# A change to a kernel

A Trainium2 kernel in Tile. Each change is traced through the code before it is run; then its result is given, and at the end why.

## The inputs

From the reference program:

~~~python
D_MODEL = 1024
BATCH = 1
SEQ = 512
DEPTH = 1
SSM_WIDTH = 512
SSM_GROUP = 16
SSM_GROUPS = SSM_WIDTH // SSM_GROUP
SSM_STATE = 64
NSA_HEADS = 8
NSA_KV_HEADS = 2
NSA_REP = NSA_HEADS // NSA_KV_HEADS
HEAD_DIM = 64
NSA_WIDTH = NSA_HEADS * HEAD_DIM
KV_WIDTH = NSA_KV_HEADS * HEAD_DIM
CMP_BLOCK = 32
CMP_STRIDE = 16
CMP_HIDDEN = 128
SEL_BLOCK = 64
N_SELECT = 16
WINDOW = 512
Q_BLOCK = 128
N_BRANCH = 2
D_FF = 2816
CONV_WIDTH = 3
PLE_DIM = 256
EPS = 1e-6
NEG = -1e30
FORCE_BONUS = 100.0
OFF_SSM = 0
OFF_Q = OFF_SSM + SSM_WIDTH
OFF_KV = OFF_Q + NSA_WIDTH
OFF_NSA_GATE = OFF_KV + 6 * KV_WIDTH
OFF_MERGE = OFF_NSA_GATE + 3 * NSA_HEADS
IN_WIDTH = OFF_MERGE + N_BRANCH * D_MODEL
kernel_name = 'hybrid_s5_nsa_convffn_ple'
~~~

The reference program's inputs, by name, type and shape:

~~~text
x: float32 [1, 512, 1024]
p: float32 [1, 1, 512, 256]
g_mix: float32 [1, 1024]
w_in: float32 [1, 1024, 3864]
ssm_a_re: float32 [1, 32, 64]
ssm_a_im: float32 [1, 32, 64]
ssm_log_dt: float32 [1, 32]
ssm_b_re: float32 [1, 32, 64, 16]
ssm_b_im: float32 [1, 32, 64, 16]
ssm_c_re: float32 [1, 32, 16, 64]
ssm_c_im: float32 [1, 32, 16, 64]
ssm_d: float32 [1, 512]
ssm_w_glu: float32 [1, 512, 512]
cmp_pe_k: float32 [1, 32, 64]
cmp_pe_v: float32 [1, 32, 64]
cmp_wk1: float32 [1, 2048, 128]
cmp_wk2: float32 [1, 128, 64]
cmp_wv1: float32 [1, 2048, 128]
cmp_wv2: float32 [1, 128, 64]
w_br_ssm: float32 [1, 512, 1024]
w_br_nsa: float32 [1, 512, 1024]
w_out: float32 [1, 1024, 1024]
g_ffn: float32 [1, 1024]
w_up: float32 [1, 1024, 5632]
conv_w: float32 [1, 3, 5632]
conv_b: float32 [1, 5632]
w_down: float32 [1, 2816, 1024]
g_ple: float32 [1, 1024]
w_ple_gate: float32 [1, 1024, 1024]
w_ple_proj: float32 [1, 256, 1024]
g_final: float32 [1024]
~~~

## The kernel

This version passes the check below. Parts that the changes do not touch are left out, as marked.

~~~python
import math
from contextlib import ExitStack
import concourse.bass as bass
import concourse.tile as tile
from concourse import mybir
from concourse._compat import with_exitstack
from concourse.masks import make_identity
F32 = mybir.dt.float32
F32R = mybir.dt.float32r
I32 = mybir.dt.int32
AF = mybir.ActivationFunctionType
ALU = mybir.AluOpType
AX = mybir.AxisListType
PSUM = bass.MemoryType.PSUM
MUL, ADD, SUB = ALU.mult, ALU.add, ALU.subtract
P = 128
T = 512
NQ = T // P
D = 1024
KD = D // P
H = 8
HD = 64
NCMP = 32
SSMW = 512
NPAIR = 16
L = 4
NCH = T // L
HC = NCH // 2
# ... lines 29 to 39 stand in the diff
@with_exitstack
def hybrid_kernel(ctx: ExitStack, tc: tile.TileContext, A, out):
    nc = tc.nc
    V, G, S, PE = nc.vector, nc.gpsimd, nc.scalar, nc.tensor
    def dr(name, off, ap):
        t = A[name]
        return bass.AP(tensor=t.tensor, offset=t.offset + off, ap=ap)
    def tt(o, a, b, op, e=V):
        e.tensor_tensor(o, a, b, op=op)
    def ts(o, a, s1, s2=None, op0=MUL, op1=None, e=V):
        if op1 is None:
            e.tensor_scalar(o, a, s1, None, op0=op0)
        else:
            e.tensor_scalar(o, a, s1, s2, op0=op0, op1=op1)
    def stt(o, a, s, b, op0, op1, e=V):
        e.scalar_tensor_tensor(o, a, s, b, op0=op0, op1=op1)
    gtmp = {}
    def stg(o, a, s, b, op0, op1):
        k = len(o.shape) > 2
        if k not in gtmp:
            gtmp[k] = pP.tile([P, 8, NPAIR] if k else [P, NPAIR], F32, name=f"gt{k}")
        ts(gtmp[k], a, s, None, op0, None, G)
        tt(o, gtmp[k], b, op1, G)
    def copy(o, a):
        S.activation(o, a, AF.Copy)
    def split(hi, lo, src, e=V):
        copy(hi, src)
        tt(lo, src, hi, SUB, e)
    def mm3(ps, lh, ll, rh, rl, start, stop):
        PE.matmul(ps, lh, rh, start=start, stop=False)
        PE.matmul(ps, lh, rl, start=False, stop=False)
        PE.matmul(ps, ll, rh, start=False, stop=stop)
    def pool(name, bufs=1, side=None, space=None):
        kw = {"name": name, "bufs": bufs, "reuse_waits": "tile"}
# ... lines 74 to 78 left out
    cp = ctx.enter_context(pool("const"))
    pn = ctx.enter_context(pool("norm"))
    pw = ctx.enter_context(pool("weights", 2))
    psp = ctx.enter_context(pool("psum", 1, space=PSUM))
    BANKS = {"acc": 2, "s": 2, "t": 2, "o": 2}
    def bank(tag, name):
        return psp.tile([P, 512], F32, tag=tag, name=name, bufs=BANKS[tag])
    def slot(p, tag, shape, dt, name):
        return p.tile(shape, dt, tag=tag, name=name, bufs=1)
    pud = ctx.enter_context(pool("bounce", space=bass.MemoryType.DRAM))
    ident = cp.tile([P, P], F32, name="ident")
    make_identity(nc, ident)
    def small(tag, n=1, bufs=4):
        return cp.tile([P, n], F32, name=tag, tag=tag, bufs=bufs)
    STEP_B = (math.sqrt(D) / 2) ** (1 / 3)
    STEP_A = (STEP_B * 3 / 8) ** (1 / 5)
    FIRST = float(0x5F3759DF - 2 ** 31 + round(math.log2(STEP_A) * 2 ** 23))
    def rstd_of(ss, ss2=None, n=1):
        v, y, t = (small(f"r{c}{n}", n) for c in "vyt")
        ts(v, ss, 0.0 if ss2 is None else ss2, D * EPS, ADD, ADD)
        ts(y.bitcast(I32), v.bitcast(I32), -0.5, FIRST, MUL, ADD)
        for last_ in range(2):
            if n == 1:
                stt(t, y, v, y, MUL, MUL)
            else:
                tt(t, y, y, MUL)
                tt(t, t, v, MUL)
            if last_:
                stt(y, t, 3 * STEP_B ** 2, y, SUB, MUL)
            else:
                stt(t, t, -10 / 3 * STEP_A ** 2, t, ADD, MUL)
                stt(y, t, 5 * STEP_A ** 4, y, ADD, MUL)
        return y
    def gvec(name, p):
        g = p.tile([P, D], F32, name="g_" + name)
        nc.sync.dma_start(g, dr(name, 0, [[0, P], [1, D]]))
        return g
    def halves(t):
        return [t[:, i * 512:i * 512 + 512] for i in range(2)]
    def scaled(dst, src, r):
        for i, (o, x) in enumerate(zip(dst, src)):
            if i:
                S.activation(o, x, AF.Copy, scale=r)
            else:
                ts(o, x, r)
    def norm(dst, src):
        ss = small("ss", 2)
        for i, x in enumerate(halves(src)):
            S.activation(pw.tile([P, 512], F32, name="sq", tag="mg"), x, AF.Square, accum_out=ss[:, i:i + 1])
        scaled(halves(dst), halves(src), rstd_of(ss[:, 0:1], ss[:, 1:2]))
    def to_t(xs, qt, gain, dst, banks=range(4), tags="tttt"):
        n, w = 4 // len(xs), len(xs) * P
        for b in banks:
            ps = bank(tags[b], "nt")
            for k in range(n):
                for j, x in enumerate(xs):
                    c = (n * b + k) * P
                    PE.transpose(ps[:, k * w + j * P:k * w + (j + 1) * P], x[:, c % x.shape[1]:c % x.shape[1] + P], ident)
            parts = [(n * b + k, ps[:, k * w:k * w + w], gains[:, gain, n * b + k:n * b + k + 1]) for k in range(n)]
            for k, x, g in parts:
                S.activation(dst(0, k, qt, w), x, AF.Copy, scale=g)
            for k, x, g in parts:
                stt(dst(1, k, qt, w), x, g, dst(0, k, qt, w), MUL, SUB)
    def last(engine):
        return next(i for i in reversed(nc.cur_bb.bb.instructions) if i.engine == engine)
    turn = [0]
    def either():
        turn[0] ^= 1
        return ("acc", "o")[turn[0]]
    def wraw(name, ld, row0, c0, kt, c, raw=None):
# ... lines 149 to 155 stand in the diff
            raw = wraw(name, ld, row0, c0, kt, c)
        if keep is None:
            hi = pw.tile([P, kt * c], F32R, name="wh", tag="wh").rearrange("p (k c) -> p k c", k=kt)
            lo = pw.tile([P, kt * c], F32R, name="wl", tag="wl").rearrange("p (k c) -> p k c", k=kt)
        else:
            hi, lo = keep
        split(hi, lo, raw, e)
        return hi, lo
    def proj(c0, e=V, w=None):
        hi, lo = w or wload("w_in", INW, 0, c0, KD, P, e)
        ps = bank("acc", "pj")
        for k in range(KD):
            mm3(ps, hi[:, k], lo[:, k], n1h[:, k], n1l[:, k], k == 0, k == KD - 1)
        return ps
    n1h = slot(pn, "nh", [P, KD, T], F32R, "n1h")
    n1l = slot(pn, "nl", [P, KD, T], F32R, "n1l")
    sA = ExitStack()
    pa = sA.enter_context(pool("attn_in"))
    sY = ExitStack()
    py = sY.enter_context(pool("ssm_out", 1, "right"))
    sS = ExitStack()
    pS = sS.enter_context(pool("ssm", 1, "right"))
# ... lines 178 to 240 stand in the diff
    def v_passes(qt, passes):
        if qt not in vps:
            vps[qt] = bank(either(), "vps")
        for n in passes:
            nn, x = ((n1h, 0), (n1l, 0), (n1h, 1))[n]
            for k in range(KD):
                PE.matmul(vps[qt][:, :280], nn[:, k, qt * P:(qt + 1) * P], WV[:, x, k], start=n + k == 0,
                          stop=n == 2 and k == KD - 1)
    def v_out(qt):
        ps = vps[qt]
        vv = VV[:, qt].rearrange("p b g x d -> p (b g) x d")
        split(vv[:, :, 0], vv[:, :, 1], ps[:, 0:256].rearrange("p (a d) -> p a d", d=HD))
# ... lines 253 to 277 stand in the diff
            uw.append([pw.tile([P, KD * P], F32R, name=n, tag=n).rearrange("p (k c) -> p k c", k=KD)
                       for n in ("wh", "wl")])
            copy(uw[ct][0], uraw[ct])
        else:
            tt(uw[ct][1], uraw[ct], uw[ct][0], SUB)
    pjb, pjo, pjs = {}, {}, []
    def embedded(i, qt, passes=range(3)):
        if (i, qt) not in pjb:
            pjb[i, qt] = bank(either(), "pje")
        for n in passes:
            for k in range(2):
                PE.matmul(pjb[i, qt], pT[int(n == 1)][:, k, qt * P:(qt + 1) * P], wp[i][:, int(n == 2), k], start=n + k == 0,
                          stop=n + k == 3)
    def embedded_out(i, qt):
        n = 4 * i + qt
        if n == 0:
            pjs.append(slot(pa, "v4", [P, 2, 512], F32, "pjs0"))
            pjs.append(wv0[:, 1].rearrange("p (k a) b -> p k (a b)", k=2))
        elif n == 4:
            t = slot(pS, "Uc", [P, 4, 512], F32, "pjs2")
            pjs.extend((t[:, :2], t[:, 2:]))
# ... lines 299 to 388 stand in the diff
    behind = ExitStack()
    behind.enter_context(tc.issue_after(trig_at))
    aim = prm[:, 1]
    def st(name, shape=(P, NPAIR), dt=F32, tag=None):
        return pP.tile(list(shape), dt, name=name, tag=tag or name)
    def exp_of(dst, x, tag, e):
        mul = stg if e is G else stt
        xc, n, r, q = (st(f"{tag}{c}") for c in "xnrq")
        sc = st(f"{tag}s", dt=I32)
        ts(xc, x, -87.0, 88.0, ALU.max, ALU.min, e=e)
        ts(n, xc, math.log2(math.e), MAGIC, MUL, ADD, e=e)
        ts(n, n, MAGIC, None, SUB, e=e)
        mul(r, n, -0.693359375, xc, MUL, ADD)
        mul(r, n, 2.12194440054690583e-4, r, MUL, ADD)
        ts(q, r, 1.0 / 5040, e=e)
        for f in (720, 120, 24, 6, 2, 1):
            mul(q, q, 1.0 / f, r, ADD, MUL)
        ts(sc, n, 127.0, 8388608.0, ADD, MUL, e=e)
        mul(dst, q, 1.0, sc.bitcast(F32), ADD, MUL)
    lre, dt, lr, rho, th = (st(n) for n in ("lre", "dt", "lr", "rho", "th"))
    ts(lre, prm[:, 0], -1e-4, None, ALU.min, e=G)
    exp_of(dt, prm[:, 2], "e0", G)
    tt(lr, lre, dt, MUL, e=G)
    tt(th, aim, dt, MUL, e=G)
    C0 = 2 * math.pi / 4096
    c1 = math.floor(C0 * 2 ** 18) / 2 ** 18
    c2 = math.floor((C0 - c1) * 2 ** 29) / 2 ** 29
    c3 = C0 - c1 - c2
    kk, fl, rd = st("kk"), st("fl"), st("rd")
    ts(kk, th, 1.0 / C0, MAGIC, MUL, ADD, e=G)
    ts(kk, kk, MAGIC, None, SUB, e=G)
# ... lines 420 to 422 left out
    ts(fl, fl, 1 / (2 * math.pi), e=G)
    ts(rd, kk, 1 / 4096.0, MAGIC, MUL, ADD, e=G)
    ts(rd, rd, MAGIC, None, SUB, e=G)
# ... lines 426 to 428 left out
    for i, m in enumerate(MS):
        G.memset(mt[:, i:i + 1], m)
    sh8 = (P, 8, NPAIR)
    exp_of(rho, lr, "e1", G)
    mtb = mt[:, :, None].to_broadcast(list(sh8))
    ang, aq, az, asn, acs, at = (st(n, sh8) for n in ("ang", "aq", "az", "asn", "acs", "at"))
    tt(ang, kk[:, None, :].to_broadcast(list(sh8)), mtb, MUL)
    ts(aq, ang, 1 / 4096.0, MAGIC, MUL, ADD)
    ts(aq, aq, MAGIC, None, SUB)
    stt(ang, ang, 1 / 4096.0, aq, MUL, SUB)
    tt(at, fl[:, None, :].to_broadcast(list(sh8)), mtb, MUL)
    tt(ang, ang, at, ADD)
    ts(aq, ang, 4.0, MAGIC, MUL, ADD)
    ts(aq, aq, MAGIC, None, SUB)
# ... lines 443 to 445 left out
    ts(asn, az, 1 / 362880.0)
    for f in (-5040.0, 120.0, -6.0):
        stt(asn, asn, 1 / f, az, ADD, MUL)
    stt(asn, asn, 1.0, ang, ADD, MUL)
    ts(acs, az, -1 / 3628800.0)
    for f in (40320.0, -720.0, 24.0, -2.0):
        stt(acs, acs, 1 / f, az, ADD, MUL)
    ts(acs, acs, 1.0, None, ADD)
    qc, qs = (st(n, sh8) for n in ("qc", "qs"))
    stt(qc, aq, -1.0, aq, MUL, ALU.max)
    ts(qs, qc, -1.0, 2.0, MUL, ADD)
    tt(qs, qs, aq, MUL)
    ts(qc, qc, -1.0, 1.0, MUL, ADD)
    tt(COS, acs, qc, MUL)
    tt(at, asn, qs, MUL)
    tt(COS, COS, at, SUB)
# ... lines 462 to 469 left out
    for n, a, b in ((2, 1, 1), (3, 2, 1), (4, 2, 2)):
        tt(PR[:, :, n], PR[:, :, a], PR[:, :, b], MUL)
        tt(pt, PI[:, :, a], PI[:, :, b], MUL)
        tt(PR[:, :, n], PR[:, :, n], pt, SUB)
# ... lines 474 to 479 left out
    ts(nr, PR[:, :, 1], -1.0, None, ADD)
# ... lines 481 to 483 left out
    V.reciprocal(den, den)
    tt(kr, nr, lre, MUL)
    tt(pt, PI[:, :, 1], aim, MUL)
    tt(kr, kr, pt, ADD)
    tt(kr, kr, den, MUL)
    tt(ki, PI[:, :, 1], lre, MUL)
    tt(pt, nr, aim, MUL)
    tt(ki, ki, pt, SUB)
    tt(ki, ki, den, MUL)
    shb = [P, NPAIR, 16]
    bt = st("bt", shb)
    krb, kib = kr[:, :, None].to_broadcast(shb), ki[:, :, None].to_broadcast(shb)
    tt(bb[:, 0], braw[:, 0], krb, MUL)
    tt(bt, braw[:, 1], kib, MUL)
    tt(bb[:, 0], bb[:, 0], bt, SUB)
# ... lines 499 to 521 stand in the diff
    def rotate(dst, src, n, lv, tmp, e):
        sh = [P, NPAIR, n]
        cR = COS[:, 1 + lv, :, None].to_broadcast(sh)
        sR = SIN[:, 1 + lv, :, None].to_broadcast(sh)
        tt(tmp[0], src[1], sR, MUL, e)
        tt(tmp[1], src[0], sR, MUL, e)
        tt(dst[0], src[0], cR, MUL, e)
        tt(dst[1], src[1], cR, MUL, e)
        tt(dst[0], dst[0], tmp[0], SUB, e)
        tt(dst[1], dst[1], tmp[1], ADD, e)
    MID = HC // 2
    tab = [slot(pS, f"tab{i}", [P, NPAIR, HC], F32, f"tab{i}") for i in range(2)]
    tabm = [st(f"tabm{i}", (P, NPAIR, MID // 2)) for i in range(2)]
    G.memset(tab[0][:, :, MID:MID + 1], 1.0)
    G.memset(tab[1][:, :, MID:MID + 1], 0.0)
# ... lines 537 to 540 left out
    for t, c, sign in zip(tab, (COS, SIN), (1.0, -1.0)):
        S.activation(t[:, :, 0], c[:, 6], AF.Copy, scale=sign)
        x = t[:, :, HC - 1:HC]
        S.activation(t[:, :, 1:MID], bass.AP(tensor=x.tensor, offset=x.offset, ap=[*x.ap[:2], [-1, MID - 1]]),
                     AF.Copy, scale=sign)
    behind.close()
    tab_at = last(mybir.EngineType.Pool)
    sP.close()
    with tc.issue_after(tab_at):
        maskb = pa.tile([P, T], F32, name="maskb")
        G.memset(maskb, 0.0)
        G.affine_select(out=maskb, in_=maskb, pattern=[[-1, T]], compare_op=ALU.is_ge, fill=NEG, base=384,
                        channel_multiplier=1)
        maskc = pa.tile([P, NQ, NCMP], F32, name="maskc")
        G.memset(maskc, 0.0)
        G.affine_select(out=maskc, in_=maskc, pattern=[[P, NQ], [-16, NCMP]], compare_op=ALU.is_ge, fill=NEG, base=-31,
                        channel_multiplier=1)
        rowok = pa.tile([P, 1], F32, name="rowok")
        G.memset(rowok, 1.0)
        G.affine_select(out=rowok, in_=rowok, pattern=[[0, 1]], compare_op=ALU.is_ge, fill=0.0, base=-31,
                        channel_multiplier=1)
        blk = pa.tile([P, 4], F32, name="blk")
        G.memset(blk, 1.0)
        G.affine_select(out=blk, in_=blk, pattern=[[-32, 4]], compare_op=ALU.is_ge, fill=0.0, base=0, channel_multiplier=1)
        G.affine_select(out=blk, in_=blk, pattern=[[32, 4]], compare_op=ALU.is_ge, fill=0.0, base=31, channel_multiplier=-1)
    ud = pud.tile([4, P, L, NCH], F32, name="ud")
    Uc = slot(pS, "Uc", [P, NPAIR, NCH], F32, "Uc")
    for ct in range(4):
        un = pw.tile([P, L, NCH], F32, name="un", tag="mg")
        copy(un, proj(ct * P, w=uw[ct] if ct < 2 else None).rearrange("p (c j) -> p j c", j=L))
# ... lines 571 to 590 left out
    def ssm_quarter(q):
# ... lines 592 to 596 left out
        halves = [slice(64 * g, 64 * g + 64) for g in range(2)]
        tb, sb = (t[:, None, pq].to_broadcast([P, 2, 4, HC]) for t in tab)
        def powers(dsts, n, m, p0, p1, b0, b1, ops, e):
            sh = [P, 4, n, 16]
            a0, a1 = (p[:, pq, :n, None].to_broadcast(sh) for p in (p0, p1))
            c0, c1 = (b[:, pq, None, :].to_broadcast(sh) for b in (b0, b1))
# ... lines 603 to 634 left out
        tt(rr[1], f4[1], rr[1], SUB)
        tps = bank("t", "tps")
        S.activation(tps.rearrange("p (a b) -> p a b", a=4), ident[:, None].to_broadcast([P, 4, P]), AF.Copy, scale=0.0)
        for b in range(4):
            for z, x, s0, s1 in ((Zr, Xr, True, False), (Zi, Xi, False, True)):
                for n in range(L):
                    PE.matmul(tps[32 * n:32 * n + 32, b * P + 32 * (L - 1 - n):(b + 1) * P],
# ... lines 642 to 644 left out
        copy(tz, tps.rearrange("p (a b) -> p a b", a=4))
        dec = pM.tile([P, 4, HC], F32, name="dec", tag="dec")
        copy(dec, rho4[:, pq, None].to_broadcast([P, 4, HC]))
        G.memset(dec[:, :, 0:1], 0.0)
        dq = dec.rearrange(flat)
        for h in range(2):
            if h:
                c4 = [pM.tile([P, 4], F32, name=f"c4{i}", tag=f"c4{i}") for i in range(4)]
                for i, (x, y) in enumerate(((0, 0), (1, 1), (0, 1), (1, 0))):
                    tt(c4[i], rr[x][:, 0, :, HC - 1], RC[y][:, pq], MUL)
                for i, op in enumerate((ADD, SUB, ADD, ADD)):
                    x = rr[i // 2][:, 1, :, 0]
                    tt(x, x, c4[i], op)
            for i in range(2):
                x = rr[i][:, h].rearrange(flat)
                V.tensor_tensor_scan(x, dq, x, 0.0, op0=MUL, op1=ADD)
        h = [mh(f"f{i}") for i in range(2)]
        so = [t[:, :, 1:].rearrange("p a (h c) -> p h a c", h=2) for t in SR]
        for f, w in zip(h, rr):
            tt(f, w, tb, MUL)
            tt(w, w, sb, MUL)
        tt(so[0], h[0], rr[1], SUB)
        tt(so[1], h[1], rr[0], ADD)
        sr = [t[:, :, :NCH] for t in SR]
        yps = bank("t", "yps")
        for j in range(L):
            o = [yps[32 * b:32 * b + 32, j * NCH:(j + 1) * NCH] for b in range(4)]
            for b in range(4):
                PE.matmul(o[b], tz[:, b, 32 * j:32 * j + 32], Uc[:, 4 * q + b], start=True, stop=False)
            for x, s, last in ((Xr, sr[0], False), (Xi, sr[1], True)):
                for b in range(4):
                    PE.matmul(o[b], x[:, b, j + 1].rearrange("p g c -> p (g c)"), s[:, b], start=False, stop=last)
        stt(un, un, dcol[:, q:q + 1], yps, MUL, ADD)
        S.activation(yT[:, q].rearrange(flat), un, AF.Gelu_apprx_tanh)
    W2 = pa.tile([P, 2, HD], F32, name="W2")
    nc.sync.dma_start(W2[:, 0], dr("cmp_wk2", 0, [[HD, P], [1, HD]]))
    nc.sync.dma_start(W2[:, 1], dr("cmp_wv2", 0, [[HD, P], [1, HD]]))
    W2d = pa.tile([P, 2, HD], F32, name="W2d")
    G.tensor_copy(W2d, W2[:, 0:1].to_broadcast([P, 2, HD]))
    KK = slot(pa, "kv", [P, 2, 2, T], F32R, "KK")
    KC = pa.tile([P, 2, 2, 64], F32R, name="KC")
    QT = slot(cp, "h16", [P, 4, 2, T], F32R, "QT")
# ... lines 687 to 693 stand in the diff
    w1s = [[w1load("cmp_wk1", c, wk1[:, c]) for c in range(2)], [w1load("cmp_wv1", 0, wv1)]]
    def compress_in(i):
        ps = proj(OFF_KV + i * P)
        for g in range(2):
            for j in range(2):
                x = ps[64 * g:64 * g + 64, j:j + 1]
                (V.tensor_copy if g else copy)(
                    FL[64 * j:64 * j + 64, i, :, g, 0:NCMP - 1],
                    bass.AP(tensor=x.tensor, offset=x.offset, ap=[x.ap[0], [2, 16], [16, NCMP - 1]]))
    def queries(i):
        ps = proj(OFF_Q + i * P)
        split(QT[:, i, 0], QT[:, i, 1], ps)
    def keys(br):
        ps = proj(OFF_KV + 256 + 256 * br)
        for g in range(2):
            s0, o0 = 64 * g, 64 * (1 - g)
            copy(KK[s0:s0 + 64, br, g], ps[s0:s0 + 64])
            tt(KK[o0:o0 + 64, br, g], ps[s0:s0 + 64], KK[s0:s0 + 64, br, g], SUB)
    def compress(i):
        hps = bank("acc", "hps")
        for c in range(2):
            if c == len(w1s[i]):
                w1s[i].append(w1load("cmp_wv1", 1, pw.tile([P, 8, P], F32, name="w1", tag="wr", bufs=3)))
            for k in range(8):
                PE.matmul(hps[:, 0:64], w1s[i][c][:, k], FL[:, i, 8 * c + k].rearrange("p g n -> p (g n)"),
                          start=(c == 0 and k == 0), stop=(c == 1 and k == 7))
        kps = bank("s", "kps")
        h1 = pa.tile([P, 64], F32, name=f"hid{i}")
        pe = small("pe")
        copy(pe, hps[:, NCMP - 1:NCMP])
        S.activation(h1, hps[:, 0:64], AF.Gelu_apprx_tanh, bias=pe)
        if i == 0:
            PE.matmul(kps[:, 0:64], W2d.rearrange("p a d -> p (a d)"), h1, start=True, stop=True)
            kv = kps[:, 0:64].rearrange("p (g n) -> p g n", g=2)
            for s in range(2):
                r = slice(64 * s, 64 * s + 64)
                split(KC[r, 0, :, 32 * s:32 * s + 32], KC[r, 1, :, 32 * s:32 * s + 32], kv[r])
            return None
        VC = slot(pa, "v4", [P, 2, 4, 2, HD], F32R, "VC")
        hid = pw.tile([P, 2, 4, NCMP], F32, name="hidv", tag="mg")
        V.tensor_copy(hid, h1.rearrange("p (g n) -> p g n", g=2)[:, :, None].to_broadcast([P, 2, 4, NCMP]))
        for g in range(2):
            PE.matmul(kps[:, 64 * g:64 * g + 64], hid[:, g].rearrange("p r n -> p (r n)"), W2[:, 1],
                      start=True, stop=True)
            vc = pw.tile([P, 4, HD], F32, name="vc", tag="mg")
            tt(vc, kps[:, None, 64 * g:64 * g + 64].to_broadcast([P, 4, HD]),
               blk[:, :, None].to_broadcast([P, 4, HD]), MUL)
# ... lines 741 to 764 left out
        ps = bank("acc", "pj")
# ... lines 766 to 768 left out
        S.activation(dst, ps, AF.Tanh, scale=0.5)
# ... lines 770 to 774 left out
        ps = bank("s", "cs")
# ... lines 776 to 784 left out
        S.activation(sc, sc, AF.Exp, scale=HD ** -0.5)
# ... lines 786 to 800 left out
        for _ in gate(t1(dt_), gate_weights(dt_, (V, G)[dt_ % 2])):
# ... lines 802 to 820 left out
            sg, yg = (pw.tile([P, T], F32, name=n, tag="mg") for n in ("sg", "yg"))
# ... lines 822 to 828 left out
    class Unit:
# ... lines 830 to 855 left out
        def transposed(self, kt):
# ... lines 857 to 861 left out
            self.ph[kt], self.pl[kt] = (pt.tile([P, T], F32R, name=n, tag=n, bufs=3)[:, :w] for n in ("ph", "pl"))
# ... lines 863 to 879 left out
        ps = bank("acc", "br")
# ... lines 881 to 896 left out
        for n, (steps, _) in enumerate(jobs):
# ... lines 898 to 915 left out
    for qt in range(NQ):
# ... lines 917 to 919 left out
    for n, u in enumerate(units):
# ... lines 921 to 923 left out
        for i in range(NQ):
            kt = NQ - 1 - i
            u.transposed(kt)
# ... lines 927 to 929 left out
            if nxt:
                nxt.scores(kt)
            pend = (u, kt, units[n - 1] if n else None)
            with tc.issue_after(gate_at):
                for _ in range(1 if nxt else 2):
                    next(fill, None)
    pend[0].values(pend[1], pend[2])
    attended = [last(e) for e in (mybir.EngineType.DVE, mybir.EngineType.Activation)]
    for _ in fill:
# ... lines 939 to 941 left out
    mTh = pm_.tile([P, KD, T], F32R, name="mTh")
    w0h = pm_.tile([P, KD, 512], F32R, name="w0h")
    hres = slot(cp, "h16", [P, NQ, D], F32, "hres")
    oS = slot(pa, "kv", [P, 2, 4, T], F32R, "oS")
    with tc.issue_after(attended[0]), tc.issue_after(attended[1]):
# ... lines 947 to 951 left out
    for d2 in range(4):
        hi, lo = wload("w_br_nsa", D, 0, d2 * 256, 4, 256, V)
        for dd in range(2):
            dt_ = 2 * d2 + dd
            ps = bank(either(), "br")
            for k in range(4):
                c = dd * P
                mm3(ps, hi[:, k, c:c + P], lo[:, k, c:c + P], oS[:, 0, k], oS[:, 1, k], k == 0, k == 3)
            mg = t2()[:, dt_]
            stt(mg, mg, 1.0, ps, ADD, MUL)
            stt(mg, t1(dt_), 0.5, mg, MUL, ADD)
        if d2 % 2:
            mTls.append(slot(*((py, "t8"), (po, "t16"))[d2 // 2], [P, 4, T], F32R, f"mTl{d2 // 2}"))
            for dt_ in range(2 * d2 - 2, 2 * d2 + 2):
                split(mTh[:, dt_], mTl(dt_), t2()[:, dt_])
    w0l = [slot(py, "y8", [P, 4, 512], F32R, "w0l0"), slot(pa, "v8", [P, 4, 512], F32R, "w0l1")]
    w1h, w1l = (slot(p, t, [P, KD, 512], F32R, n) for p, t, n in ((po, "y16", "w1h"), (pa, "kv", "w1l")))
    for hf in range(2):
        for c in range(4):
# ... lines 971 to 985 stand in the diff
    for qt in range(NQ):
        nc.sync.dma_start(hres[:, qt], dr("x", qt * P * D, [[D, P], [1, D]]))
    for qp in range(2):
        for hf, qt in ((0, 0), (0, 1), (1, 0), (1, 1)) if qp == 0 else ((0, 2), (1, 2), (0, 3), (1, 3)):
            cs = slice(hf * 512, hf * 512 + 512)
            qs_ = slice(qt * P, (qt + 1) * P)
            ps = bank(either(), "wo")
            for k in range(KD):
                mm3(ps, mTh[:, k, qs_], mTl(k)[:, qs_], (w0h, w1h)[hf][:, k],
                    w1l[:, k] if hf else w0l[k // 4][:, k % 4], k == 0, k == KD - 1)
            stt(hres[:, qt, cs], ps, 0.5, hres[:, qt, cs], MUL, ADD)
        for j in range(2):
            norm(xg[:, j], hres[:, 2 * qp + j])
        to_t([xg[:, j] for j in range(2)], 2 * qp, 0, lambda x, k, q, w: (n2h, n2l)[x][:, k, q * P:q * P + w],
# ... lines 1000 to 1003 left out
    free = {1: [f"S{i}" for i in range(18)], 2: [f"B{i}" for i in range(22)]}
    class Slot:
        def __init__(self, name, n, dt=F32, tag=None):
            self.n, self.tag, self.half = n, tag, None
            if tag is None and n == 1 and (not free[1] or shared[dt]):
# ... lines 1009 to 1012 left out
                self.half, self.t = shared[dt].pop(0)
                return
            self.tag = tag or free[n].pop(0)
            self.t = pf.tile([P, n * 512], dt, tag=self.tag, name=name, bufs=1)
        def parts(self, n=2):
            return self.t.rearrange("p (k c) -> p k c", k=n)
        def done(self):
            if self.half is None:
                free[self.n].append(self.tag)
                return
            self.half.users -= 1
            if not self.half.users:
                self.half.done()
# ... lines 1026 to 1028 left out
    HT = T // 2
# ... lines 1030 to 1081 left out
    def convolved(f):
# ... lines 1083 to 1085 left out
        cv = Slot("cv", 2, tag=cvs[f % 2]).parts()
# ... lines 1087 to 1122 left out
    with tc.manual_schedule(engines={mybir.EngineType.PE}):
# ... lines 1124 to 1153 left out
        for i in range(2):
            for qt in range(NQ):
                cs = (D0, D1)[i]
# ... lines 1157 to 1162 left out
        def onto(qt, cs, x, op=ADD, e=V):
# ... lines 1164 to 1169 left out
        def gate_part(c):
            raw = wraw("w_ple_gate", D, 2 * c * P, 0, 2, 512)
# ... lines 1172 to 1219 left out
        def pair_of_weights():
            return [pw.tile([P, 2, 512], F32R, name=n, tag=n) for n in ("wh", "wl")]
# ... lines 1222 to 1239 left out
        def normed(qp):
            xns = [[Slot("xn", 1) for _ in range(2)] for _ in range(2)]
            sn = pf.tile([P, 4], F32, name=f"ssn{qp}")
            for i in range(2):
                for j in range(2):
                    S.activation(pw.tile([P, 512], F32, name="sq", tag="mg"), halves(hres[:, 2 * qp + j])[i], AF.Square,
                                 accum_out=sn[:, 2 * i + j:2 * i + j + 1])
# ... lines 1247 to 1290 left out
        WG.append(lambda x, k: wg0[k][x])
        after = [last(e) for e in (mybir.EngineType.DVE, mybir.EngineType.Activation)]
        turned = transposed(1, normed(1))
        wg1 = [slot(pn, t, [P, KD, 512], F32R, n) for t, n in (("nh", "wg1h"), ("nl", "wg1l"))]
        for c in range(4):
            with tc.issue_after(after[0]), tc.issue_after(after[1]):
                wload("w_ple_gate", D, 2 * c * P, 512, 2, 512, (V, G)[c % 2],
                      keep=[w[:, 2 * c:2 * c + 2] for w in wg1])
        WG.append(lambda x, k: wg1[x][:, k])
        sg4 = Slot("g4", 2)
        g4 = sg4.t
        nc.sync.dma_start(g4, dr("g_final", 0, [[0, P], [1, D]]))
        sgs = [Slot("sgt", 1) for _ in range(2)]
        sgn = [0]
        ss = [pf.tile([P, 4], F32, name=f"ssf{qt}") for qt in range(NQ)]
        def gated(hf, qt):
            pj = pjs[hf, qt]
            pieces = ((0, 256), (256, 256)) if hf and qt == NQ - 1 else ((0, 512),)
            for i, (c0, w) in enumerate(pieces):
                pg = bank(either(), "pg")
                c = slice(c0, c0 + w)
                hc = slice(hf * 512 + c0, hf * 512 + c0 + w)
                for k in range(KD):
                    mm3(pg[:, c], n3_(0, k, qt, P), n3_(1, k, qt, P), WG[hf](0, k)[:, c], WG[hf](1, k)[:, c],
                        k == 0, k == KD - 1)
                sg = Slot("sgt", 1, tag=sgs[sgn[0] % 2].tag).t
                sgn[0] += 1
                S.activation(sg[:, c], pg[:, c], AF.Tanh, scale=0.5)
                stt(sg[:, c], sg[:, c], 1.0, pj[:, c], ADD, MUL)
                stt(hres[:, qt, hc], sg[:, c], 0.5, hres[:, qt, hc], MUL, ADD)
                x = hf + i
                if x == 2:
                    V.tensor_tensor_reduce(out=sg[:, c], in0=hres[:, qt, hc], in1=hres[:, qt, hc], scale=1.0, scalar=0.0,
                                           op0=MUL, op1=ADD, accum_out=ss[qt][:, x:x + 1])
                else:
                    S.activation(pw.tile([P, 512], F32, name="sq", tag="mg")[:, :w], hres[:, qt, hc], AF.Square,
                                 accum_out=ss[qt][:, x:x + 1])
                if x == 2:
                    tt(ss[qt][:, 0:1], ss[qt][:, 0:1], ss[qt][:, 1:2], ADD)
                tt(hres[:, qt, hc], hres[:, qt, hc], g4[:, hc], MUL, G)
            if hf == 1:
                xn = pw.tile([P, D], F32, name="xf", tag="wr", bufs=3)
                r = rstd_of(ss[qt][:, 0:1], ss[qt][:, x:x + 1])
                for i, (o, x) in enumerate(zip(halves(xn), halves(hres[:, qt]))):
                    if i:
                        ts(o, x, r)
                    else:
                        S.activation(o, x, AF.Copy, scale=r)
                    (nc.sync, nc.scalar)[i].dma_start(
                        bass.AP(tensor=out.tensor, offset=out.offset + qt * P * D + i * 512, ap=[[D, P], [1, 512]]), o)
        for n, (hf, qt) in enumerate([(hf, qt) for qp in range(2) for hf in range(2) for qt in (2 * qp, 2 * qp + 1)]):
            if n in (2, 3):
# ... lines 1343 to 1351 stand in the diff
    import concourse.bacc as _bacc
    import concourse.tile as _tile
    from concourse import mybir as _mybir
# ... lines 1355 to 1362 stand in the diff
    for i, (shape, dtype) in enumerate(_OUTS):
        dt = _mybir.dt.from_np(_np.dtype(dtype))
        outs.append(nc.dram_tensor(f"out_{i}_dram", shape, dt, kind="ExternalOutput").ap())
    with _tile.TileContext(nc, **TCARGS) as tc:
        hybrid_kernel(tc, args, outs[0])
    r = _run(nc, [arrays], core_ids=[0])
    got = tuple(r.results[0][f"out_{i}_dram"] for i in range(len(_OUTS)))
    return got[0]
~~~

## The check

Each version is built for the chip and then run in the instruction-level simulator with its race detector on. The run must end, and the outputs must be finite and agree with the reference within bounds. A version can fail by a data race, a semaphore race, a deadlock, NaN or inf, wrong values, a read of memory that it has not written, or a refusal by the build. The simulator fills memory that was never written with NaN and refuses most reads of bytes that still belong to an earlier tile. Tile gives a tile its slot at its first write; tiles of one tag take their slots in the order in which the code first writes them, while other ready work may be reordered; a deadlock over slots is found when the kernel is built. The race detector takes semaphore waits and drains, with what follows from them, as order. Queue order serves between TensorE's matmuls and transposes, except in the row-tile case below; on another engine it does not order a compute instruction's write after an earlier compute instruction's read, whatever the distance. It also counts as data races, when nothing orders them, two engines on one PSUM bank and 32-partition quadrant, reads included; two matmuls from different row tiles of one tiling mode into one bank and quadrant; and two Pool instructions in which different Q7 cores both read or both write the same 16 partitions, the cores being counted from each operand's start partition. A wait on an engine's compute instruction covers its earlier compute instructions. Most reads of SBUF or PSUM bytes last written under another tensor's name are refused, padding included.

## Change 1, to the kernel above

~~~diff
--- before.py
+++ after.py
@@ -29,11 +29,10 @@
 DFF = 2816
 NF = DFF // P
 PLE = 256
-INW = 3864
+INW = 29 * P
 OFF_Q = 512
 OFF_KV = 1024
-OFF_GATE = 1792
-OFF_M = 1816
+OFF_M = 13 * P
 EPS = 1e-6
 NEG = -1e30
 MAGIC = 12582912.0
@@ -149,7 +148,8 @@
         if raw is None:
             raw = pw.tile([P, kt * c], F32, name="wr", tag="wr", bufs=3)
             raw = raw.rearrange("p (k c) -> p k c", k=kt)
-        nc.sync.dma_start(raw, dr(name, row0 * ld + c0, [[ld, P], [P * ld, kt], [1, c]]))
+        n = (row0 // (kt * P)) * (ld // c) + c0 // c
+        nc.sync.dma_start(raw, dr(name, n * P * kt * c, [[kt * c, P], [c, kt], [1, c]]))
         return raw
     def wload(name, ld, row0, c0, kt, c, e=V, keep=None, raw=None):
         if raw is None:
@@ -178,63 +178,52 @@
     COS, SIN = (pS.tile([P, 8, NPAIR], F32, name=n) for n in ("COS", "SIN"))
     PR, PI = (pS.tile([P, NPAIR, 5], F32, name=n) for n in ("PR", "PI"))
     rho4 = pS.tile([P, NPAIR], F32, name="rho4")
-    dcol = pS.tile([P, 4], F32, name="dcol")
     bb = pS.tile([P, 2, NPAIR, 16], F32, name="bb")
     CT = pS.tile([P, 2, NPAIR, 16], F32, name="CT")
+    cols = cp.tile([P, NCOLS], F32, name="cols")
+    gmix, gains, dcol, prm, pes, cvp = (cols[:, a:b] for a, b in zip(COLS, COLS[1:]))
+    gains, prm, pes, cvp = (t.rearrange("p (a b) -> p a b", a=a) for t, a in ((gains, 2), (prm, 3), (pes, 2), (cvp, 4)))
     sP = ExitStack()
     pP = sP.enter_context(pool("ssm_prep", 1, "right"))
-    prow = pP.tile([NPAIR, 3, P], F32, name="prow")
-    dlog = pP.tile([NPAIR, 2], F32, name="dlog")
-    drow = pP.tile([4, P], F32, name="drow")
-    perow = pP.tile([NPAIR, 2, P], F32, name="perow")
-    braw = pP.tile([P, 2, NPAIR, 16], F32, name="braw")
-    craw = pP.tile([P, 2, 4, 2, HD], F32, name="craw")
+    bcraw = pP.tile([P, 4, NPAIR, 16], F32, name="bcraw")
     sX = ExitStack()
     px = sX.enter_context(pool("x", 1, "right"))
-    xall = slot(cp, "h16", [P, NQ, D], F32, "xall")
-    xts = [xall[:, qt] for qt in range(NQ)]
-    sq = px.tile([P, D], F32, name="sq")
+    xT = slot(cp, "h16", [P, NQ, KD, P], F32, "xT")
+    rows = [px.tile([P, D], F32, name=f"row{qt}", tag=f"row{qt % 3}") for qt in range(NQ)]
     wv0 = slot(py, "y8", [P, 2, KD, P], F32, "wv0")
-    grow = wv0[0:1, 1].rearrange("p a b -> p (a b)")
-    ones = pP.tile([1, P], F32, name="ones")
-    G.memset(ones, 1.0)
-    grow2 = pP.tile([2 * KD, P], F32, name="grow2")
-    gains = cp.tile([P, 2, KD], F32, name="gains")
+    root = px.tile([P, P], F32, name="root")
+    G.memset(root, math.sqrt(D))
+    half = px.tile([P, 1], F32, name="half")
+    G.memset(half, -0.5)
     def xload(qt):
-        nc.sync.dma_start(xts[qt], dr("x", qt * P * D, [[D, P], [1, D]]))
-    pin = slot(pa, "v4", [P, NQ, PLE], F32, "pin")
+        nc.sync.dma_start(rows[qt], dr("x", qt * P * D, [[D, P], [1, D]]))
+        nc.sync.dma_start(xT[:, qt], dr("x_t", qt * P * D, [[D, P], [P, KD], [1, P]]))
+    pin = slot(pa, "v4", [P, 2, T], F32, "pin")
     pT = [slot(pS, f"tab{i}", [P, 2, T], F32R, f"pT{x}") for i, x in enumerate("hl")]
     wpr = slot(pa, "v8", [P, 2, 2, 512], F32, "wpr")
     wp = [slot(*t, [P, 2, 2, 512], F32R, f"wp{i}") for i, t in enumerate(((pS, "Uc"), (pa, "ptc")))]
     pjd = pud.tile([2, NQ, P, 512], F32, name="pjd")
     def wpload(i):
-        nc.sync.dma_start(wpr[:, i], dr("w_ple_proj", i * 512, [[D, P], [P * D, 2], [1, 512]]))
-    nc.sync.dma_start(grow, dr("g_mix", 0, [[D, 1], [1, D]]))
-    nc.sync.dma_start(pin, dr("p", 0, [[PLE, P], [P * PLE, NQ], [1, PLE]]))
+        nc.sync.dma_start(wpr[:, i], dr("w_ple_proj", i * D * P, [[D, P], [512, 2], [1, 512]]))
+    nc.scalar.dma_start(cols, dr("cols", 0, [[NCOLS, P], [1, NCOLS]]))
+    for k in range(2):
+        nc.sync.dma_start(pin[:, k], dr("p_t", k * T, [[2 * T, P], [1, T]]))
     wpload(0)
     xload(0)
     wpload(1)
-    xload(1)
-    nc.scalar.dma_start(dlog, dr("ssm_log_dt", 0, [[2, NPAIR], [1, 2]]))
-    nc.scalar.dma_start(prow[:, 0], dr("ssm_a_re", 0, [[P, NPAIR], [1, P]]))
-    nc.scalar.dma_start(prow[:, 1], dr("ssm_a_im", 0, [[P, NPAIR], [1, P]]))
-    nc.scalar.dma_start(drow, dr("ssm_d", 0, [[P, 4], [1, P]]))
     VV = slot(pa, "v8", [P, NQ, 2, 2, 2, HD], F32R, "VV")
     gates = pa.tile([P, NQ, 24], F32, name="gates")
     WV = slot(pa, "kv", [P, 2, KD, 280], F32R, "WV")
-    VCOLS = ((OFF_KV + 384, 0, P, wv0[:, 0]),
-             (OFF_KV + 640, P, P + 24, slot(py, "t8", [P, KD, P + 24], F32, "wv1")))
-    for c0, w0, w, raw in VCOLS:
-        nc.sync.dma_start(raw, dr("w_in", c0, [[INW, P], [P * INW, KD], [1, w]]))
-    for qt in range(2, NQ):
+    VCOLS = ((0, P, wv0[:, 0]), (P, P + 24, slot(py, "t8", [P, KD, P + 24], F32, "wv1")))
+    for w0, w, raw in VCOLS:
+        nc.sync.dma_start(raw, dr("w_v", P * KD * w0, [[KD * w, P], [w, KD], [1, w]]))
+    for qt in range(1, NQ):
         xload(qt)
     uraw = [wraw("w_in", INW, 0, ct * P, KD, P) for ct in range(2)]
-    for i, nm in enumerate(("g_ffn", "g_ple")):
-        nc.sync.dma_start(grow2[i * KD:(i + 1) * KD], dr(nm, 0, [[P, KD], [1, P]]))
     ss4 = small("ss4", NQ + 1, 1)
     vps = {}
     def wv(x, i):
-        _, w0, w, raw = VCOLS[i]
+        w0, w, raw = VCOLS[i]
         return WV[:, x, :, w0:w0 + w], raw
     def wv_lo(i):
         tt(wv(1, i)[0], wv(1, i)[1], wv(0, i)[0], SUB)
@@ -253,25 +242,23 @@
         S.activation(gates[:, qt], ps[:, 256:280], AF.Tanh, scale=0.5)
         ts(gates[:, qt], gates[:, qt], 0.5, 0.5, MUL, ADD)
     def squared(qt):
-        S.activation(sq, xts[qt], AF.Square, accum_out=ss4[:, qt:qt + 1])
-    G.tensor_copy(prow[:, 2].rearrange("p (g s) -> p g s", g=2), dlog[:, :, None].to_broadcast([NPAIR, 2, HD]))
-    prm = pP.tile([P, 3, NPAIR], F32, name="prm")
-    def x_scaled(qt, r):
-        for i, x in enumerate(halves(xts[qt])):
-            stt(x, x, r, gbs[i], MUL, MUL)
-    def t_high(qt):
-        res = []
-        for b in range(2):
-            ps = bank("t", "nt")
-            for k in range(4):
-                PE.transpose(ps[:, k * P:(k + 1) * P], xts[qt][:, (4 * b + k) * P:(4 * b + k + 1) * P], ident)
-            o = (slice(None), slice(4 * b, 4 * b + 4), slice(qt * P, qt * P + P))
-            res.append((o, ps.rearrange("p (k t) -> p k t", k=4)))
-            copy(n1h[o], res[-1][1])
-        return res
-    def t_low(res):
-        for o, ps in res:
-            tt(n1l[o], ps, n1h[o], SUB)
+        S.activation(rows[qt], rows[qt], AF.Square, accum_out=ss4[:, qt:qt + 1])
+    gm8 = gmix[:, :, None].to_broadcast([P, KD, P])
+    rbp = {}
+    def spread(qt, s2=0.0):
+        r = small("rx")
+        ts(r, ss4[:, qt:qt + 1], s2, D * EPS, ADD, ADD, G)
+        tt(r, r, half, ALU.pow, G)
+        dg = px.tile([P, P], F32, name="dg", tag="dg", bufs=1)
+        ts(dg, ident, r, None, MUL, None, G)
+        if not rbp:
+            rbp[0] = bank("s", "rb")
+        PE.matmul(rbp[0][:, qt * P:(qt + 1) * P], root, dg, start=True, stop=True)
+    def n_parts(qt):
+        o = (slice(None), slice(None), slice(qt * P, qt * P + P))
+        tt(xT[:, qt], xT[:, qt], rbp[0][:, None, qt * P:(qt + 1) * P].to_broadcast([P, KD, P]), MUL)
+        copy(n1h[o], xT[:, qt])
+        tt(n1l[o], xT[:, qt], n1h[o], SUB)
     uw = []
     def u_split(ct, part):
         if not part:
@@ -299,90 +286,69 @@
         pjo[i, qt] = pjs[n // 2][:, n % 2]
         copy(pjo[i, qt], pjb[i, qt])
     with tc.manual_schedule(engines={mybir.EngineType.PE, mybir.EngineType.Activation, mybir.EngineType.DVE}):
-        gbs = [bank("s", f"gb{i}") for i in range(2)]
-        for ps, g in zip(gbs, halves(grow)):
-            PE.matmul(ps, ones, g, start=True, stop=True)
-        pps = bank("t", "pps")
-        for i in (2, 0, 1):
-            PE.transpose(pps[:, i * 16:(i + 1) * 16], prow[:, i], ident[:NPAIR, :NPAIR])
-        copy(prm.rearrange("p a b -> p (a b)"), pps[:, :48])
         for k in range(2):
-            ps = bank(either(), "ptr")
+            copy(pT[0][:, k], pin[:, k])
+            tt(pT[1][:, k], pin[:, k], pT[0][:, k], SUB)
+        for k in range(2):
+            copy(wp[0][:, 0, k], wpr[:, 0, k])
+        tt(wp[0][:, 1], wpr[:, 0], wp[0][:, 0], SUB)
+        x0 = halves(rows[0])
+        S.activation(x0[0], x0[0], AF.Square, accum_out=ss4[:, 0:1])
+        V.tensor_tensor_reduce(out=x0[1], in0=x0[1], in1=x0[1], scale=1.0, scalar=0.0, op0=MUL, op1=ADD,
+                               accum_out=ss4[:, NQ:])
+        for qt in range(NQ):
+            tt(xT[:, qt], xT[:, qt], gm8, MUL, G)
+            if qt == 0:
+                tt(wp[1][:, 1], wpr[:, 1], wp[1][:, 0], SUB, G)
+        for n in range(2):
             for qt in range(NQ):
-                PE.transpose(ps[:, qt * P:(qt + 1) * P], pin[:, qt, k * P:(k + 1) * P], ident)
-            copy(pT[0][:, k], ps)
-            tt(pT[1][:, k], ps, pT[0][:, k], SUB)
-        copy(wp[0][:, 0], wpr[:, 0])
-        tt(wp[0][:, 1], wpr[:, 0], wp[0][:, 0], SUB)
-        PE.transpose(pps[:, 48:52], drow, ident[:4, :4])
-        copy(dcol, pps[:, 48:52])
-        for n in range(3):
-            for qt in range(2):
                 embedded(0, qt, (n,))
-        x0 = halves(xts[0])
-        S.activation(sq[:, :512], x0[0], AF.Square, accum_out=ss4[:, 0:1])
-        V.tensor_tensor_reduce(out=sq[:, 512:], in0=x0[1], in1=x0[1], scale=1.0, scalar=0.0, op0=MUL, op1=ADD,
-                               accum_out=ss4[:, NQ:])
-        x_scaled(0, rstd_of(ss4[:, 0:1], ss4[:, NQ:]))
+        spread(0, ss4[:, NQ:])
+        for qt in range(NQ):
+            embedded(0, qt, (2,))
         copy(wp[1][:, 0], wpr[:, 1])
-        tt(wp[1][:, 1], wpr[:, 1], wp[1][:, 0], SUB, G)
-        squared(1)
-        t0 = t_high(0)
-        t_low(t0)
+        n_parts(0)
         for qt in range(2):
             embedded_out(0, qt)
-        for qt in (2, 3):
-            embedded(0, qt)
-        x_scaled(1, rstd_of(ss4[:, 1:2]))
-        copy(*wv(0, 0))
+        squared(1)
         for qt in range(2):
             embedded(1, qt)
+        copy(*wv(0, 0))
+        wv_lo(0)
+        V.tensor_copy(*wv(0, 1))
+        spread(1)
         for qt in (2, 3):
             embedded_out(0, qt)
-        squared(2)
-        t1_ = t_high(1)
-        squared(3)
-        V.tensor_copy(*wv(0, 1))
-        t_low(t1_)
         for qt in (2, 3):
             embedded(1, qt)
+        wv_lo(1)
+        squared(2)
+        n_parts(1)
         for qt in range(2):
             embedded_out(1, qt)
-        wv_lo(0)
-        r = rstd_of(ss4[:, 2:4], n=2)
-        x_scaled(2, r[:, 0:1])
-        wv_lo(1)
-        v_passes(0, (0, 1))
-        v_passes(1, (0, 1))
+        v_passes(0, (0, 1, 2))
+        spread(2)
+        squared(3)
         for qt in (2, 3):
             embedded_out(1, qt)
-        t2_ = t_high(2)
-        x_scaled(3, r[:, 1:2])
-        t_low(t2_)
+        n_parts(2)
+        v_passes(1, (0, 1, 2))
+        spread(3)
         trig_at = last(mybir.EngineType.DVE)
-        for qt in range(2):
-            v_passes(qt, (2,))
         u_split(0, 0)
-        t3_ = t_high(3)
-        t_low(t3_)
         u_split(0, 1)
+        n_parts(3)
+        v_passes(2, (0, 1, 2))
+        v_out(0)
         u_split(1, 0)
-        for qt in range(2):
-            v_out(qt)
         zero_at = last(mybir.EngineType.Activation)
-        v_passes(2, (0, 1, 2))
+        u_split(1, 1)
+        v_out(1)
         v_passes(3, (0, 1, 2))
-        u_split(1, 1)
         for qt in (2, 3):
             v_out(qt)
-    first_v = last(mybir.EngineType.PE)
-    nc.sync.dma_start(perow[:, 0], dr("cmp_pe_k", 0, [[P, NPAIR], [1, P]]))
-    nc.sync.dma_start(perow[:, 1], dr("cmp_pe_v", 0, [[P, NPAIR], [1, P]]))
-    for i, nm in enumerate(("ssm_b_re", "ssm_b_im")):
-        nc.sync.dma_start(braw[:, i], dr(nm, 0, [[16, P], [2048, NPAIR], [1, 16]]))
-    for i, nm in enumerate(("ssm_c_re", "ssm_c_im")):
-        for dup in range(2):
-            nc.sync.dma_start(craw[:, i, :, dup], dr(nm, 0, [[HD, P], [HD * P, 4], [1, HD]]))
+    nc.sync.dma_start(bcraw, dr("bc", 0, [[4 * 256, P], [1, 4 * 256]]))
+    braw = bcraw[:, 0:2]
     for (i, qt), t in pjo.items():
         nc.sync.dma_start(pjd[i, qt], t)
     sX.close()
@@ -499,23 +465,10 @@
     tt(bb[:, 1], braw[:, 0], kib, MUL)
     tt(bt, braw[:, 1], krb, MUL)
     tt(bb[:, 1], bb[:, 1], bt, ADD)
-    with tc.issue_after(first_v):
-        ppe = bank("s", "ppe")
-        PE.transpose(ppe[:, 32:32 + 2 * KD], grow2, ident[:2 * KD, :2 * KD])
-        for i in range(2):
-            PE.transpose(ppe[:, i * 16:16 + i * 16], perow[:, i], ident[:NPAIR, :NPAIR])
-    V.tensor_copy(gains.rearrange("p a b -> p (a b)"), ppe[:, 32:32 + 2 * KD])
     FL = slot(pa, "ptc", [P, 2, 16, 2, NCMP], F32, "FL")
     for i in range(2):
-        copy(FL[:, i, :, :, NCMP - 1], ppe[:, i * 16:16 + i * 16, None].to_broadcast([P, 16, 2]))
-    for i in range(2):
-        cps = bank("s", "cps")
-        with tc.issue_after(first_v):
-            for c in range(4):
-                PE.transpose(cps[:, c * P:(c + 1) * P], craw[:, i, c].rearrange("p d s -> p (d s)"), ident)
-        cv = cps.rearrange("p (a g c) -> p a g c", g=2, c=16)
-        for g in range(2):
-            S.activation(CT[64 * g:64 * g + 64, i], cv[64 * g:64 * g + 64, :, g], AF.Copy, scale=(1.0, -1.0)[i])
+        copy(FL[:, i, :, :, NCMP - 1], pes[:, i, :, None].to_broadcast([P, 16, 2]))
+        S.activation(CT[:, i], bcraw[:, 2 + i], AF.Copy, scale=(1.0, -1.0)[i])
     RC = [pS.tile([P, NPAIR], F32, name=f"RC{i}") for i in range(2)]
     tt(RC[0], rho4, COS[:, 7], MUL)
     tt(RC[1], rho4, SIN[:, 7], MUL)
@@ -687,7 +640,7 @@
     with tc.issue_after(tab_at):
         G.memset(KC.bitcast(F32), 0.0)
     def w1load(nm, c, t):
-        nc.sync.dma_start(t, dr(nm, c * 1024 * P, [[P, P], [P * P, 8], [1, P]]))
+        nc.sync.dma_start(t, dr(nm, c * 1024 * P, [[8 * P, P], [P, 8], [1, P]]))
         return t
     wk1 = slot(py, "t8", [P, 2, 8, P], F32, "wk1")
     wv1 = slot(pa, "v4", [P, 8, P], F32, "wv1c")
@@ -971,15 +924,6 @@
             ks, k4 = slice(2 * c, 2 * c + 2), slice(2 * (c % 2), 2 * (c % 2) + 2)
             keep = (w1h[:, ks], w1l[:, ks]) if hf else (w0h[:, ks], w0l[c // 2][:, k4])
             wload("w_out", D, 2 * c * P, hf * 512, 2, 512, (G, V)[hf], keep=keep)
-    crow = pw.tile([44, 4, P], F32, name="crow", tag="mg")
-    cvp = cp.tile([P, 4, 44], F32, name="cvp")
-    for i in range(3):
-        nc.sync.dma_start(crow[:, i], dr("conv_w", i * 2 * DFF, [[P, 44], [1, P]]))
-    nc.sync.dma_start(crow[:, 3], dr("conv_b", 0, [[P, 44], [1, P]]))
-    ps = bank("s", "cvps")
-    for i in range(4):
-        PE.transpose(ps[:, i * 44:(i + 1) * 44], crow[:, i], ident[:44, :44])
-    V.tensor_copy(cvp.rearrange("p a b -> p (a b)"), ps[:, :176])
     n2h = slot(pn, "nh", [P, KD, T], F32R, "n2h")
     n2l = slot(pn, "nl", [P, KD, T], F32R, "n2l")
     xg = slot(pa, "ptc", [P, 2, D], F32, "xg")
@@ -1343,9 +1287,40 @@
                 next(turned)
             gated(hf, qt)
 TCARGS = {"schedule_with_timeline_sim": True}
-_INS = ['x', 'p', 'g_mix', 'w_in', 'ssm_a_re', 'ssm_a_im', 'ssm_log_dt', 'ssm_b_re', 'ssm_b_im', 'ssm_c_re', 'ssm_c_im',
-        'ssm_d', 'ssm_w_glu', 'cmp_pe_k', 'cmp_pe_v', 'cmp_wk1', 'cmp_wk2', 'cmp_wv1', 'cmp_wv2', 'w_br_ssm', 'w_br_nsa',
-        'w_out', 'g_ffn', 'w_up', 'conv_w', 'conv_b', 'w_down', 'g_ple', 'w_ple_gate', 'w_ple_proj', 'g_final']
+NCOLS = 284
+COLS = (0, 8, 24, 28, 76, 108, NCOLS)
+def laid_out(i):
+    import numpy as np
+    def tiles(w, kt, c):
+        k, n = w.shape
+        return w.reshape(k // (kt * P), kt, P, n // c, c).transpose(0, 3, 2, 1, 4)
+    def col(v):
+        return v.reshape(-1, P).T
+    i = {n: np.asarray(a).reshape(np.asarray(a).shape[1:] if n != "g_final" else np.asarray(a).shape) for n, a in i.items()}
+    x, w_in = i["x"], i["w_in"]
+    v0, v1 = w_in[:, 1408:1536], w_in[:, 1664:1816]
+    cols = [col(i[n]) for n in ("g_mix", "g_ffn", "g_ple", "ssm_d", "ssm_a_re", "ssm_a_im")]
+    cols.append(col(np.repeat(i["ssm_log_dt"], HD)))
+    cols += [col(i[n]) for n in ("cmp_pe_k", "cmp_pe_v")] + [col(r) for r in (*i["conv_w"], i["conv_b"])]
+    bs = [i[n].reshape(NPAIR, P, 16).transpose(1, 0, 2) for n in ("ssm_b_re", "ssm_b_im")]
+    cs = [i[n].reshape(NPAIR, 2, 16, HD).transpose(1, 3, 0, 2).reshape(P, NPAIR, 16) for n in ("ssm_c_re", "ssm_c_im")]
+    out = {
+        "x": x,
+        "x_t": x.reshape(NQ, P, KD, P).transpose(0, 3, 2, 1),
+        "p_t": i["p"].reshape(T, 2, P).transpose(2, 1, 0),
+        "w_ple_proj": i["w_ple_proj"].reshape(2, P, 2, 512).transpose(2, 1, 0, 3),
+        "cols": np.concatenate(cols, 1),
+        "bc": np.stack(bs + cs, 1),
+        "w_in": tiles(np.concatenate([w_in[:, :13 * P], w_in[:, 1816:]], 1), KD, P),
+        "w_v": np.concatenate([tiles(v, KD, v.shape[1]).ravel() for v in (v0, v1)]),
+        "g_final": i["g_final"],
+        "cmp_wk2": i["cmp_wk2"], "cmp_wv2": i["cmp_wv2"],
+    }
+    for n, kt, c in (("cmp_wk1", 8, P), ("cmp_wv1", 8, P), ("ssm_w_glu", 4, 256), ("w_br_ssm", 4, 256),
+                     ("w_br_nsa", 4, 256), ("w_out", 2, 512), ("w_up", KD, P), ("w_down", 2, 512),
+                     ("w_ple_gate", 2, 512)):
+        out[n] = tiles(i[n], kt, c)
+    return out
 _OUTS = [((1, 512, 1024), 'float32')]
 def kernel(**inputs):
     import numpy as _np
@@ -1355,8 +1330,8 @@
     from concourse.bass_utils import run_bass_kernel_spmd as _run
     nc = _bacc.Bacc("TRN2", target_bir_lowering=False, num_devices=1)
     arrays, args = {}, {}
-    for name in _INS:
-        a = _np.ascontiguousarray(inputs[name])
+    for name, a in laid_out(inputs).items():
+        a = _np.ascontiguousarray(a)
         arrays[f"in_{name}_dram"] = a
         args[name] = nc.dram_tensor(f"in_{name}_dram", a.shape, _mybir.dt.from_np(a.dtype), kind="ExternalInput").ap()
     outs = []
~~~

### Trace

1. Hunks in order.
- Constants: `INW` = 3712, `OFF_M` = 1664, `OFF_GATE` removed.
- `wraw`: addresses host-tiled weights by tile number `n`.
- Set-up: new `cols` with views, `bcraw`, `xT` (tag h16), `rows` (tags row0 to row2), `root`, `half`; `pin` transposed; new loads; `w_v`.
- `wv`: shorter tuple.
- `squared` in place; new `spread` (Pool ops, tag dg, bank s) and `n_parts`.
- Manual block: reordered, transposes gone, Pool multiplies added; one `bc` load.
- `FL` from `pes`, `CT` from `bcraw`.
- `w1load`: new strides.
- `crow` and the `cvp` transposes removed.
- Host `laid_out`; `kernel` loops over it.

2. Does `wraw` find the right tile? `tiles` gives [K block, column block, p, kt, c], matching `[[kt * c, P], [c, kt], [1, c]]`. `w_in`: 29 column blocks, `ld // c` = 29; 1664 + (3864 − 1816) = 3712 agrees with `INW`. Columns used in the printed lines: SSM input 0 to 384, Q 512 to 896, compress 1024 and 1152, keys 1280 and 1536, all multiples of 128 below 1664. `w_out` with hf = 1, c = 3: row0 = 768, n = 3·2 + 1 = 7, the last of 8 tiles. `w_br_nsa`, d2 = 3: n = 3 of 4. `gate_part`: n = 2c, the hf = 0 tiles. The loads of `w_up`, `w_down`, `ssm_w_glu`, `w_br_ssm` and the use of `OFF_M` are left out; their kt and c cannot be compared with `laid_out`.

3. Do the `cols` bounds fit? Widths are 8, 16, 4, 48 (a_re 16, a_im 16, log_dt 32·64/128 = 16), 32 and 4·44 = 176; running sums 8, 24, 28, 76, 108, 284 equal `COLS`. `prm[:, 2]` at partition g·64 + s, pair a, is log_dt[2a + g], as the old broadcast gave. `NCOLS` is a module global defined before the kernel runs. One DMA writes `cols` whole before any view is read.

4. Other layouts. `x_t`[qt, p, k, t] = x[qt·128 + t, k·128 + p], matching `n1h[:, k, tokens]` and `gmix[p, k]`. `p_t`[p, k, t]: row pitch 2T, offset k·T, as loaded. `w_ple_proj`[i, p, k, c]: offset i·131072 = `i * D * P`, pitch 1024. `w_v`: v0 holds 131072 elements, and the second offset is `P * KD * 128` = 131072; columns 1408 and 1664 are the old `OFF_KV + 384` and `+ 640`. `w1load`: row c·1024 + k·128 + p, as before. `bs`[p, a, c] sits at flat a·2048 + p·16 + c, the old pattern. `cs`[g·64 + s, a, c] is C of group 2a + g, channel c, state s; the old transpose gave row 128·blk + 32a' + 16g + c, the same element. All agree.

5. Is the norm value unchanged? r = (ss + D·EPS)^−0.5. `dg` = diag(r), and `root.T @ dg` gives out[m, n] = 32·r[n] on all partitions, which is 1/sqrt(mean + EPS) for token n. `xT` is multiplied by `gm8` on Pool, then by this on DVE. The mathematics holds.

6. Are the new operands legal? `ts(r, ss4..., s2, D * EPS, ADD, ADD, G)` and `ts(dg, ident, r, ...)` are Pool ops on SBUF only. `tt(xT, xT, rbp...)` runs on DVE with one PSUM input. `tt(r, r, half, ALU.pow, G)` is new: whether Pool's tensor_tensor has a pow operation, and how accurate it is, the Trainium skill does not say. This stays open. All Pool operands start at partition 0, so each Q7 core keeps its own 16 partitions.

7. Do the `rows` slots cycle? `rows[3]` shares tag row0 with `rows[0]`, bufs 1. Its load needs the release of `rows[0]`, whose users are the two in-place squares early in the manual block; they need only `xload(0)`. The SP loads behind it are `xT[:, 3]` and `uraw`, none of which those squares await. Ahead of the squares on ACT and DVE sit the `pT` and `wp[0]` splits, fed by earlier loads. No cycle. Space: rows take 12 KiB in place of `sq` at 4 KiB, while `craw` (4 KiB) and the row staging tiles go and `bcraw` adds 2 KiB over `braw`; the total cannot be formed.

8. Bank s and accumulation. `rbp[0]` is one bank, written four times at columns 0, 128, 256, 384 with start and stop. The Trainium skill, PSUM — Partial Sum Buffer, states that a first matmul clears bits and keeps data, so earlier columns survive and nothing accumulates. `spread(1)` on PE against `n_parts(0)` on DVE touch one tile on two engines, which Tile serialises per bank.

9. Do acc and o cycle? `either()` gives o, acc, o, acc for `pjb[0, 0..3]`, filling all four slots. `pjb[1, 0]` and `[1, 1]` follow `embedded_out(0, 0..1)`; `[1, 2..3]` follow `embedded_out(0, 2..3)`. `vps[0]` (o) follows `embedded_out(1, 0..1)`; `vps[1]` takes the acc slot so freed; `vps[2]` (o) follows `embedded_out(1, 2)`; `vps[3]` (acc) follows `embedded_out(1, 3)`. Every release is traced earlier. `pjs0` takes v4 after the `pin` reads, the second `pjs` entry is `wv0[:, 1]`, now unused by `grow`, and `pjs2` takes Uc after the last `wp[0]` matmul. `VV` needs `wpr` released: its readers are the ACT copies, the DVE subtract and the Pool subtract, none behind `v_out`.

10. Who writes `wp[1][:, 0]` before its first read? The Pool loop holds `if qt == 0: tt(wp[1][:, 1], wpr[:, 1], wp[1][:, 0], SUB, G)`. The writer `copy(wp[1][:, 0], wpr[:, 1])` now stands later, after `spread(0, ...)` and the third pass of `embedded(0, ...)`. In the passing version the copy stood directly before the subtract. `wp[1]` is a fresh tile, tag ptc of `pa`, and no printed line touches it between its `slot` call and this subtract; the only lines left out before it are 74 to 78, inside `pool`. Dependencies follow trace order, so the subtract gets no wait on the copy; the copy becomes a write after the read and waits for the subtract. The subtract is also the tile's first write, so the slot is given there. `wp[1]` is the first tile of tag ptc (`FL` and `xg` come later). The Pool instruction therefore reads 2·512·4 = 4096 bytes per partition that nothing has written under the name wp1, on every schedule. Had it run on, `wp[1][:, 1]` would be NaN and pass 2 of `embedded(1, qt)` would carry it into `pjo` and the output.

11. Remaining reads. `WV`: `copy(*wv(0, 0))`, `wv_lo(0)`, `tensor_copy(*wv(0, 1))`, `wv_lo(1)` all precede `v_passes(0, ...)`. `ss4` columns 0 and 4 precede `spread(0)`, and `squared(qt)` precedes each later `spread`. `n_parts(qt)` precedes `v_passes(qt, ...)` for all four tiles. `u_split(ct, 0)` precedes part 1. Pool's queue has the four `xT` multiplies and the subtract; none awaits a later `spread`. The ACT copy at step 10 waits on the subtract, which needs only `wpload(1)`, so no deadlock arises.

12. Weighing. Layouts, banks and slots close. An open build question is Pool's pow, possible and not shown. The fault of step 10 is certain on every schedule and comes early in the run, at the Pool subtract, before any NaN reaches a matmul or output. The forecast is a refused read of unwritten `wp[1][:, 0]`, with NaN as the second possibility.

Verdict before the run: it reads memory that it has not written, or goes out of bounds (chance of passing: 2 in 100).

### Result

The version read memory that it had not written, or went out of bounds.

~~~text
RuntimeError: Attempt to read data for sbuf tensor wp1_115 (id: 31) accessed memory that's uninitialized
~~~

## Trying a fix

Step 10 found this fault: `wp1_115` in the message is `wp[1]`, read uninitialized by the Pool subtract; id 31 adds nothing further. The repair must trace `copy(wp[1][:, 0], wpr[:, 1])` before that subtract. Moving the copy keeps the subtract between the Pool multiplies.

~~~diff
--- before.py
+++ after.py
@@ -300,4 +300,5 @@
             tt(xT[:, qt], xT[:, qt], gm8, MUL, G)
             if qt == 0:
+                copy(wp[1][:, 0], wpr[:, 1])
                 tt(wp[1][:, 1], wpr[:, 1], wp[1][:, 0], SUB, G)
         for n in range(2):
@@ -307,5 +308,4 @@
         for qt in range(NQ):
             embedded(0, qt, (2,))
-        copy(wp[1][:, 0], wpr[:, 1])
         n_parts(0)
         for qt in range(2):
~~~

The copy now writes the high part first, so the subtract gets a wait on it and reads only written bytes. The copy needs only `wpload(1)`, whose SP queue predecessors await nothing behind it on Activation, so no cycle arises, and no tile or byte is added. The failed run had already passed the build. What remains open is a hidden fault: the value of Pool's `ALU.pow`, or layouts read in left-out lines. Chance of passing: 85 in 100.

The patched version passed the check.

The run confirms that the copy, traced first inside `if qt == 0`, removes the refusal, and that nothing behind it fails the check; the patched version was not run on a chip. It cures the fault. The one wait added is the dependency itself. It moves the copy ahead of the `embedded` passes in code order, leaves its place among Activation's instructions as it was, and keeps the subtract between the Pool multiplies. No other printed place needs mending.

## Why change 1 failed

Tile derives dependencies from the order in which accesses are written, so a read placed above its only writer gets no producer to wait for. In the kernel before the change, the copy stood on the line directly above the subtract, and that protected it. A chip would be harmed too (not run): the low part would depend on stale SBUF bytes, and pass 2 of `embedded(1, qt)` multiplies by it.

The trace in hindsight. Step 10 decided it: it looked for the writer of `wp[1][:, 0]`, found it later in code order, and named the Pool subtract as the reader. Step 6 left Pool's `ALU.pow` open, step 2 could not compare the left-out loads with `laid_out`, and step 7 could not form the space total. The patched version keeps all of these unchanged, so they build, and its outputs agree with the reference in the simulator; that says nothing of pow on a chip. Step 10's NaN path was not run.

To carry over. When a change moves a read or a write of a tile, check that the write whose value each read needs still comes earlier in code order, because Tile makes a read wait only for writes that come earlier there. In a split into high and low parts, the copy that writes the high part must come before the subtract that reads it, whichever of the two was moved.
